# A change to a kernel

A Trainium2 kernel in raw Bass. Each change is traced through the code before it is run; then its result is given, and at the end why.

## The inputs

From the reference program:

~~~python
D_MODEL = 1024
BATCH = 1
SEQ = 512
DEPTH = 2
N_EVEN = (DEPTH + 1) // 2
N_ODD = DEPTH // 2
MLA_HEADS = 8
MLA_Q_RANK = 384
MLA_KV_RANK = 256
MLA_NOPE = 64
MLA_ROPE = 32
MLA_V = 64
MLA_QK = MLA_NOPE + MLA_ROPE
Q_BLOCK = 128
RET_HEADS = 8
RET_DK = 64
RET_DV = 64
RET_CHUNK = 128
RET_DECAY_BASE = 5.0
GLA_HEADS = 4
GLA_DK = 128
GLA_DV = 256
GLA_GATE_RANK = 16
GLA_TAU = 16.0
GLA_CHUNK = 64
D_FF = 2816
CONV_W = 3
ROPE_THETA = 10000.0
EPS = 1e-6
EVEN_SPLIT = (MLA_Q_RANK, MLA_KV_RANK, MLA_ROPE,
              RET_HEADS * RET_DK, RET_HEADS * RET_DK, RET_HEADS * RET_DV, RET_HEADS * RET_DV)
EVEN_IN = MLA_Q_RANK + MLA_KV_RANK + MLA_ROPE + 2 * RET_HEADS * RET_DK + 2 * RET_HEADS * RET_DV
EVEN_OUT = MLA_HEADS * MLA_V + RET_HEADS * RET_DV
ODD_SPLIT = (GLA_HEADS * GLA_DK, GLA_HEADS * GLA_DK, GLA_HEADS * GLA_DV, GLA_HEADS * GLA_DV,
             GLA_GATE_RANK, GLA_GATE_RANK)
ODD_OUT = GLA_HEADS * GLA_DV
D_MIX = D_MODEL
FOX_HEADS = 8
N_GROUPS = 4
def setup_inputs(seed=0):
    out = dict(first_inputs(seed))
    for name, value in second_inputs(seed + 1).items():
        if name != "x":
            out[name + "_2"] = value
    return out
def setup_inputs(seed=0):
    import zlib
    import numpy as np
    out = dict(_drawn_inputs(seed))
    spreads = {}
    factors = {'mla_q_norm': 8.0,
     'mla_kv_norm': 8.0,
     'mla_q_head_norm': 8.0,
     'mla_k_head_norm': 8.0,
     'ret_out_norm': 13.175,
     'gla_b_gate_fwd': 2.996,
     'gla_b_gate_bwd': 3.142,
     'gla_out_norm': 12.255,
     'ffn_conv_b': 2.75,
     's5_a_re_2': 64.0,
     's5_a_im_2': 31.928,
     's5_log_dt_2': 36.304,
     's5_b_re_2': 45.888,
     's5_b_im_2': 49.872,
     's5_c_re_2': 48.296,
     's5_c_im_2': 51.496,
     's5_b_glu_2': 200.0,
     'mlstm_conv_b_2': 48.455,
     'mlstm_i_bias_2': 64.0,
     'moe_b_group_2': 27.109,
     'moe_b_expert_2': 27.149,
     'ffn_norm': 4.205}
    for name, (base, spread) in spreads.items():
        noise = np.random.default_rng([zlib.crc32(name.encode()), seed]).standard_normal(out[name].shape)
        drawn = base * np.exp(spread * noise) if base else spread * noise
        out[name] = jnp.asarray(drawn.astype(out[name].dtype))
    for name, factor in factors.items():
        out[name] = (out[name] * factor).astype(out[name].dtype)
    return out
~~~

## The kernel

This version passes the check below. Parts that the changes do not touch are left out, as marked.

~~~python
from contextlib import ExitStack
import numpy as np
import concourse.bass as bass
from concourse import mybir
ALU = mybir.AluOpType
ACT = mybir.ActivationFunctionType
F32 = mybir.dt.float32
F16 = mybir.dt.float16
U32 = mybir.dt.uint32
I32 = mybir.dt.int32
AX = mybir.AxisListType.X
MUL, ADD, SUB, MAX, MIN = ALU.mult, ALU.add, ALU.subtract, ALU.max, ALU.min
S = 512
D = 1024
KT = 8
FF = 22
# ... lines 17 to 66 left out
class Sig:
    def __init__(self, sem):
        self.sem, self.n, self.at = sem, 0, {}
    def up(self, *event):
        self.n += 1
        self.at[event] = self.n
        return self.sem, 1
    def dma(self, *event):
        self.n += 16
        self.at[event] = self.n
        return self.sem, 16
    def mark(self, *event):
        self.at[event] = self.n
    def past(self, *event):
        return self.sem, self.at[event]
# ... lines 82 to 84 left out
    def past(self, *event):
        return self.sem, 0
# ... lines 87 to 94 left out
    def wait_ge(self, sem, value):
        if self.seen.get(id(sem), 0) < value:
            self.seen[id(sem)] = value
            self.e.wait_ge(sem, value)
# ... lines 99 to 106 left out
class Kernel:
    def __init__(self, nc, ins, out, ctx):
# ... lines 109 to 121 left out
        self.PB = [ctx.enter_context(nc.psum_tensor(f"PB{i}", [128, S], F32)) for i in range(8)]
# ... lines 123 to 130 left out
        self.out_d = [nc.dram_tensor(f"moe_y{i}", (16 * 128, D), F32, kind="Internal").ap() for i in range(2)]
    def sb(self, name, shape, dt=F32):
        return self.ctx.enter_context(self.nc.sbuf_tensor(name, shape, dt))
    def s(self, name):
        if name not in self.sigs:
            if name not in self.sems:
                self.sems[name] = self.ctx.enter_context(self.nc.semaphore(name))
            self.sigs[name] = self.kind(self.sems[name])
        return self.sigs[name]
# ... lines 140 to 149 left out
    def cst(self, name, p=128, a=0, n=None):
        c, w = CST[name]
        n = w if n is None else n
        return self.csts[0:p, c + a:c + a + n]
# ... lines 154 to 521 left out
def even0_pe(k, e, w):
    m, p, a, v, g = even0_tiles(k), k.s("pe_even0"), k.s("act_even0"), k.s("dve_even0"), k.s("pool_even0")
    PB = k.PB
# ... lines 525 to 579 left out
    def ret_total(i):
        w.wait_ge(*a.past("ret_square", i))
        w.wait_ge(*a.past("ret_total", i - 1) if i else v.past("rope_sin", 18))
        e.matmul(PB[6][:, :], k.cst("bd64"), m.sq, start=True, stop=True).then_inc(*p.up("ret_total", i))
# ... lines 584 to 617 left out
    def turned(what, j):
        b = 2 * (j % 2)
        w.wait_ge(*v.past(what + "row", j))
        if what == "k" and j < 2:
            w.wait_ge(*v.past("krow", 2 * j + 1))
        elif what == "k":
            w.wait_ge(*a.past("kT", j - 2, 1))
        elif j < 2:
            w.wait_ge(*a.past("kT", j + 2, 1))
        else:
            w.wait_ge(*a.past("qT", j - 2, 0))
            w.wait_ge(*v.past("qT", j - 2, 1))
        for g in range(2):
            for h in range(4):
                o = 96 * (4 * g + h)
                x = e.transpose(PB[b + g][0:96, 128 * h:128 * h + 128], m.rows[j][:, o:o + 96], k.cst("ident"))
            x.then_inc(*p.up(what + "T", j, g))
# ... lines 635 to 714 left out
def even0_act(k, e, w):
    m, p, a, v, g = even0_tiles(k), k.s("pe_even0"), k.s("act_even0"), k.s("dve_even0"), k.s("pool_even0")
    PB, H = k.PB, k.h
# ... lines 718 to 765 left out
    for t in range(8, 12):
        act_ahead(k, e, w, "w_in_even", t)
        sc = act_evac(k, e, w, "w_in_even", t)
        e.activation(m.rg[t - 8], PB[t % 4][:, :], ACT.Silu, scale=sc).then_inc(*a.up("evac", t))
# ... lines 770 to 784 left out
    def ret_total(i):
        w.wait_ge(*p.past("ret_total", i))
        e.activation(H[i], PB[6][:, :], ACT.Copy).then_inc(*a.up("ret_total", i))
    table(0)
    table(1)
    for i in range(5):
# ... lines 791 to 800 left out
        if i > 0:
# ... lines 802 to 804 left out
            e.activation(H[3 + i], PB[4 + (i - 1) % 2][:, :], ACT.Copy).then_inc(*a.up("ret_out", i - 1))
        if i == 2:
            w.wait_ge(*p.past("k_rope"))
            e.activation(m.krow.rearrange("p j e -> p (j e)"), PB[7][:, 0:128], ACT.Copy).then_inc(*a.up("k_rope"))
# ... lines 809 to 821 left out
    def turned(what, j, g):
        t0 = (0 if what == "k" else 34) + 4 * g
        w.wait_ge(*p.past(what + "T", j, g))
        w.wait_ge(*v.past("mla_cols"))
        e.activation(k.T[0:96, t0:t0 + 4, 128 * j:128 * j + 128], heads(PB[2 * (j % 2) + g][0:96, :], 4), ACT.Identity,
                     scale=m.kcol if what == "k" else m.qcol).then_inc(*a.up(what + "T", j, g))
    def values(j):
        w.wait_ge(*p.past("v", j))
        e.activation(m.v[j], PB[MLA_V[j]][:, :], ACT.Copy).then_inc(*a.up("v", j))
# ... lines 831 to 838 left out
    def mturn(n):
# ... lines 840 to 842 left out
        e.activation(m.probT[0][n % 2], PB[0][:, :], ACT.Copy).then_inc(*a.up("turn", n))
    def attended(t):
# ... lines 845 to 847 left out
        e.activation(H[t], PB[2 + t % 2][:, :], ACT.Copy).then_inc(*a.up("att", t))
# ... lines 849 to 908 left out
def even0_dve(k, e, w):
    m, p, a, v, g = even0_tiles(k), k.s("pe_even0"), k.s("act_even0"), k.s("dve_even0"), k.s("pool_even0")
    PB, H = k.PB, k.h
# ... lines 912 to 1080 left out
    def turned(j):
        w.wait_ge(*p.past("qT", j, 1))
        e.tensor_scalar(k.T[0:96, 38:42, 128 * j:128 * j + 128], heads(PB[2 * (j % 2) + 1][0:96, :], 4), m.qcol, None, MUL).then_inc(
            *v.up("qT", j, 1))
# ... lines 1085 to 1098 left out
        e.tensor_copy(m.probT[1][n % 2], PB[1][:, :]).then_inc(*v.up("turn", n))
# ... lines 1100 to 1130 left out
def even0_pool(k, e, w):
# ... lines 1132 to 1138 left out
    e.dma_start(k.wide[:, 0:2304], k.ins["w_uq"]).then_inc(*k.s("in_wq").dma("wq"))
    e.dma_start(k.wide[:, 2304:3328], k.ins["w_ukv"][:, 0:1024]).then_inc(*k.s("in_wk").dma("wk"))
    w.wait_ge(*v.past("ckv", 1))
    e.dma_start(k.flat(30, 32, 1024), k.ins["w_ukv"][:, 1024:2048]).then_inc(*k.s("in_wv").dma("wv"))
# ... lines 1143 to 1145 left out
def ffn_at(k, layer):
    class At:
        stage, before = f"ffn{layer}", ("even0", "odd0")[layer]
        up, down = f"w_up{layer}", f"w_down{layer}"
        tmp = [k.t(36 + i) for i in range(3)]
        hid = [k.t(3 + i) for i in range(FF)]
# ... lines 1152 to 1168 left out
def s5_pe(k, e, w, t):
# ... lines 1170 to 1182 left out
    if t == S5_KERN:
        w.wait_ge(*v.past("s5_out", 3))
        w.wait_ge(*a.past("s5_turn", 0))
        for c in range(4):
            for z in range(2):
                for q in range(4):
                    st = 32 * (4 * c + q)
                    out = k.PB[4][32 * q:32 * q + 32, 128 * c:128 * c + 128].rearrange("p (j o) -> p j o", j=4)
                    x = e.matmul(out, z5.bb[z][:, st:st + 32], z5.out4[z][:, :, st:st + 32], start=z == 0, stop=z == 1,
                                 skip_group_check=True)
        x.then_inc(*p.up("s5_kern"))
def s5_act(k, e, w, t):
    z5 = s5_at(k)
    a, v, p = k.s("act_ffn1"), k.s("dve_ffn1"), k.s("pe_ffn1")
    if t == 2:
# ... lines 1198 to 1203 left out
        e.activation(z5.out[1][0], z5.out[1][0], ACT.Copy, scale=-1.0).then_inc(*a.up("s5_c"))
    if t - 1 in S5_TURNS:
        s = S5_TURNS[t - 1]
        w.wait_ge(*p.past("s5_turn", s, 0))
        e.activation(z5.driveT[0][s], k.PB[4 + 2 * (s % 2)][:, :], ACT.Copy).then_inc(*a.up("s5_turn", s))
# ... lines 1209 to 1338 left out
def s5_pool(k, e, w):
    z5 = s5_at(k)
    w.wait_ge(*k.s("pe_odd0").past("total", 7))
    e.dma_start(z5.br, k.ins["s5_br"]).then_inc(*k.s("in_s5_b").dma("re"))
    e.dma_start(z5.bi, k.ins["s5_bi"]).then_inc(*k.s("in_s5_b").dma("im"))
    e.dma_start(z5.out[0][0], k.ins["s5_cr"]).then_inc(*k.s("in_s5_c").dma("re"))
    e.dma_start(z5.out[1][0], k.ins["s5_ci"]).then_inc(*k.s("in_s5_c").dma("im"))
# ... lines 1346 to 1349 left out
def ffn_pool(k, e, w, layer):
    m = ffn_at(k, layer)
    if layer:
        e.dma_start(k.wf[:, :], k.ins["w_fox_f"]).then_inc(*k.s("in_fox_f").dma("w"))
        s5_pool(k, e, w)
    for g, tiles in enumerate((range(2 * EARLY), range(2 * EARLY, 2 * FF))):
        pool_ahead(k, e, w, m.up, tiles)
        w.wait_ge(*k.s(f"dve_{m.stage}").past("sum", "hid", g))
# ... lines 1358 to 1360 left out
def ffn_pe(k, e, w, layer):
# ... lines 1362 to 1364 left out
    for t in range(2 * FF):
        if t >= 4:
            w.wait_ge(*v.past("hid" if t % 2 else "conv", t // 2 - 2))
# ... lines 1368 to 1370 left out
    def free(bank):
        w.wait_ge(*v.past("hid", FF - 1))
# ... lines 1373 to 1397 left out
def ffn_act(k, e, w, layer):
# ... lines 1399 to 1409 left out
    def hi(i):
        g = int(i >= EARLY)
        w.wait_ge(*v.past("inv", "hid", g))
        if i >= 3:
            w.wait_ge(*v.past("lo", "hid", i - 3))
        e.activation(m.hi[i], m.hid[i], ACT.Identity, scale=m.s[g]).then_inc(*a.up("hi", "hid", i))
    for t in range(2 * FF):
# ... lines 1417 to 1419 left out
        if t % 2 == 0:
            act_evac(k, e, w, m.up, t)
            w.wait_ge(*v.past("taps", t // 4))
            if i >= 3:
                w.wait_ge(*v.past("hid", i - 3))
# ... lines 1425 to 1427 left out
            e.activation(c, c, ACT.Silu).then_inc(*a.up("gate", i))
        else:
            w.wait_ge(*v.past("hid", i))
# ... lines 1431 to 1439 left out
def ffn_dve(k, e, w, layer):
# ... lines 1441 to 1449 left out
    def total(g):
        a0, a1 = ((0, EARLY), (EARLY, FF))[g]
        w.wait_ge(*k.s("act_junk").past(m.stage, "hid", a1 - 1))
        if g:
            w.wait_ge(*v.past("inv", "hid", 0))
        e.tensor_reduce(k.small[:, 288:289], k.small[:, 256 + a0:256 + a1], AX, ADD).then_inc(*v.up("sum", "hid", g))
    def scale(g):
        w.wait_ge(*k.s(f"pool_{m.stage}").past("total", "hid", g))
        scale_of(e, w, v, k.small[:, 289:290], 20, m.s[g], m.inv[g], k.small[:, 290:291], "inv", "hid", g)
    def lo(i):
        w.wait_ge(*a.past("hi", "hid", i))
        e.scalar_tensor_tensor(m.lo[i], m.hid[i], m.s[int(i >= EARLY)], m.hi[i], MUL, SUB).then_inc(*v.up("lo", "hid", i))
    for t in range(2 * FF):
# ... lines 1463 to 1486 left out
        else:
            sc = act_evac(k, e, w, m.up, t)
            w.wait_ge(*a.past("gate", i))
            e.scalar_tensor_tensor(m.hid[i], b[:, :], sc, c, MUL, MUL).then_inc(*v.up("hid", i))
# ... lines 1491 to 1501 left out
def dve_down(k, e, w, m):
    v = k.s(f"dve_{m.stage}")
    for t in range(8):
# ... lines 1505 to 1508 left out
        w.wait_ge(*v.past("inv", "hid", 1))
        e.tensor_tensor(late, inv, m.inv[1], MUL).then_inc(*v.up("late", t))
        w.wait_ge(*k.s("pe_tile").past(m.down, t, "early"))
        w.wait_ge(*k.s("dve_split").past("sc", i))
        e.scalar_tensor_tensor(out, k.PB[OUT_BANKS[t % 4]][:, :], k.tile_scale(i), out, MUL, ADD).then_inc(*v.up("early", t))
        w.wait_ge(*k.s("pe_tile").past(m.down, t))
# ... lines 1515 to 1551 left out
    return k.PB[b[0 if q in (1, 2) else 1]][:, 256 * (q // 2):256 * (q // 2) + 256]
# ... lines 1553 to 1571 left out
def odd0_pe(k, e, w):
    m, p, a, v, g = odd0_at(k), k.s("pe_odd0"), k.s("act_odd0"), k.s("dve_odd0"), k.s("pool_odd0")
    PB = k.PB
# ... lines 1575 to 1635 left out
    def state(h, n):
# ... lines 1637 to 1645 left out
        for d in range(2):
            c = n if d == 0 else 7 - n
            r0, q = 64 * (c % 2), c // 2
            e.matmul(PB[gla_state(h, n, d)][:, 0:256], m.kc[h][d][r0:r0 + 64, 128 * q:128 * q + 128],
                     m.gv[r0:r0 + 64, q, 256 * h:256 * h + 256], start=True, stop=True, skip_group_check=True).then_inc(
                *p.up("state", h, n, d))
    def inter(h, n):
# ... lines 1653 to 1655 left out
        for d in range(2):
            c = n if d == 0 else 7 - n
            r0, q = 64 * (c % 2), c // 2
            e.matmul(gla_out(k, h, q)[r0:r0 + 64, :], m.qb[h][d][:, 64 * c:64 * c + 64], m.sst[d][(n + 1) % 2], start=False,
                     stop=False, skip_group_check=True).then_inc(*p.up("inter", h, n, d))
# ... lines 1661 to 1667 left out
    for h in range(4):
        intra(h)
        for n in range(8):
# ... lines 1671 to 1677 left out
            if (h, n) == (1, 6):
# ... lines 1679 to 1681 left out
                e.matmul(PB[0][:, 0:1], k.cst("ones"), k.small[:, 288:289], start=True, stop=True).then_inc(*p.up("bound"))
# ... lines 1683 to 1711 left out
def odd0_act(k, e, w):
    m, p, a, v, g = odd0_at(k), k.s("pe_odd0"), k.s("act_odd0"), k.s("dve_odd0"), k.s("pool_odd0")
    PB, H = k.PB, k.h
# ... lines 1715 to 1717 left out
    def gate(h, s, d):
# ... lines 1719 to 1747 left out
        if s == 7:
            w.wait_ge(*p.past("T", h, d))
            e.activation(m.kc[h][d], PB[tb][:, :], ACT.Copy).then_inc(*a.up("kdn", h, d))
# ... lines 1751 to 1763 left out
    for t in range(8, 16):
        act_ahead(k, e, w, "w_odd_v", t)
        sc = act_evac(k, e, w, "w_odd_v", t)
        e.activation(m.gr[t - 8], PB[t % 4][:, :], ACT.Silu, scale=sc).then_inc(*a.up("r", t))
# ... lines 1768 to 1776 left out
    def normed_rows(h):
# ... lines 1778 to 1784 left out
        for q in range(4):
            e.activation(m.on[:, 256 * q:256 * q + 256], gla_out(k, h, q), ACT.Copy, scale=m.ss[h % 2][:, q:q + 1]).then_inc(
# ... lines 1787 to 1815 left out
    PB, H = k.PB, k.h
# ... lines 1817 to 1886 left out
                    e.tensor_copy(new, ps).then_inc(*v.up("S", h, n, d))
# ... lines 1888 to 1892 left out
                    e.scalar_tensor_tensor(new, old, m.dec[h][d][:, c:c + 1], ps, MUL, ADD).then_inc(*v.up("S", h, n, d))
# ... lines 1894 to 1912 left out
def odd0_pool(k, e, w):
    m, p, a, v, g = odd0_at(k), k.s("pe_odd0"), k.s("act_odd0"), k.s("dve_odd0"), k.s("pool_odd0")
    w.wait_ge(*v.past("lo", "norm", KT - 1))
    e.dma_start(k.flat(40, 42, 1024, 32), k.ins["w_gate"]).then_inc(*k.s("in_gate").dma("w"))
# ... lines 1917 to 1957 left out
def pe_layernorm(k, e, w, layer):
# ... lines 1959 to 1965 left out
    for i in range(KT):
        w.wait_ge(*a.past("ln_square", i))
        e.matmul(k.PB[1][:, :], k.cst("ones"), k.t(36 + i % 2), start=i == 0, stop=i == KT - 1).then_inc(*p.up("ln_sum", i))
    for n in range(2):
        for j in range(4):
            x = e.matmul(k.PB[7][32 * j:32 * j + 32, :], m.gwr[:, 4 * n + j, :], k.x[4 * n + j], start=n == 0, stop=n == 1,
                         skip_group_check=True)
# ... lines 1973 to 1977 left out
def act_layernorm(k, e, w, layer):
# ... lines 1979 to 1981 left out
    e.activation(k.t(39), k.PB[3][:, :], ACT.Copy, scale=1.0 / D).then_inc(*a.up("ln_mean"))
# ... lines 1983 to 1989 left out
def dve_layernorm(k, e, w, layer):
# ... lines 1991 to 1993 left out
    e.tensor_reduce(m.fold, k.cst("ident").rearrange("p (j e) -> p e j", j=4), AX, ADD).then_inc(*v.up("fold"))
# ... lines 1995 to 2005 left out
def pool_layernorm(k, e, w, layer, *done):
# ... lines 2007 to 2011 left out
    e.dma_start(k.T[:, 47, 0:160], k.ins[f"w_route{layer}"]).then_inc(*k.s("in_route").dma(layer))
    e.iota(m.slot.bitcast(I32), [[1, S]], base=0, channel_multiplier=0).then_inc(*g.up("slot_int"))
    w.wait_ge(*g.now())
    e.tensor_copy(m.slot, m.slot.bitcast(I32)).then_inc(*g.up("slot"))
    e.iota(m.num.bitcast(I32), [[1, NE]], base=0, channel_multiplier=0).then_inc(*g.up("num_int"))
    e.iota(m.tok.bitcast(I32), [[128, 4]], base=0, channel_multiplier=1).then_inc(*g.up("tok_int"))
    e.memset(m.fresh, 1.0).then_inc(*g.up("fresh", 0))
    e.memset(m.fresh64, 1.0).then_inc(*g.up("fresh", 1))
    e.memset(m.one16, 1.0).then_inc(*g.up("one16"))
    e.memset(m.gwr, 0.0).then_inc(*g.up("gain_route_zero"))
    w.wait_ge(*g.now())
    e.tensor_copy(m.num, m.num.bitcast(I32)).then_inc(*g.up("num_copy"))
    e.tensor_copy(m.tok, m.tok.bitcast(I32)).then_inc(*g.up("tok"))
    e.memset(by4(m.fresh)[:, :, 0:1], 0.0).then_inc(*g.up("fresh", 2))
    e.memset(by4(m.fresh64)[:, :, 0:1], 0.0).then_inc(*g.up("fresh", 3))
    w.wait_ge(*g.now())
    e.tensor_scalar(m.tok16, m.tok, -2048.0, None, ADD).then_inc(*g.up("tok16"))
    e.tensor_scalar(m.own, m.num, 64.0, -1.0, MUL, ADD).then_inc(*g.up("own"))
    w.wait_ge(*k.s("in_route").past(layer))
    e.tensor_tensor(m.gwr[:, :, 0:20], m.wr, k.col("lng", 8 * row, n=8).unsqueeze(2).to_broadcast([128, 8, 20]), MUL).then_inc(
        *g.up("gain_route"))
    w.wait_ge(*a.past("ln_rstd"))
    w.wait_ge(*p.past("parts"))
    for i in range(4, KT):
        e.tensor_tensor(k.x[i], k.x[i], k.t(38), MUL).then_inc(*g.up("ln_scale", i))
# ... lines 2037 to 2074 left out
        turn = [(k.t(21), k.t(22)), (k.t(28), k.t(33)), (k.t(12), k.t(13)), (k.t(23), k.t(40))]
# ... lines 2076 to 2095 left out
def even1_sp(k, e, w):
# ... lines 2097 to 2101 left out
    for h in range(8):
# ... lines 2103 to 2107 left out
        j, r = h % 2, slice(64 * (h % 2), 64 * (h % 2) + 64)
        if h >= 2:
            w.wait_ge(*p.past("score", h - 2, 3))
        e.dma_start(m.qT[j][0:64, :], m.fq[h // 2][r, :]).then_inc(*k.s(f"in_head{j}").dma(h, "q"))
        e.dma_start(m.kT[j][0:64, :], m.fk[h // 2][r, :]).then_inc(*k.s(f"in_head{j}").dma(h, "k"))
        e.dma_start(m.kT[j][64:65, :], m.cum[h:h + 1, :]).then_inc(*k.s(f"in_head{j}").dma(h))
# ... lines 2114 to 2120 left out
def even1_pe(k, e, w):
    m, z5 = even1_at(k), s5_at(k)
    p, a, v, g = k.s("pe_even1"), k.s("act_even1"), k.s("dve_even1"), k.s("pool_even1")
    PB = k.PB
# ... lines 2125 to 2134 left out
    def drive(z):
# ... lines 2136 to 2141 left out
        for c in range(4):
            for s in range(4):
                for q in range(4):
                    rows = slice(32 * q, 32 * q + 32)
# ... lines 2146 to 2157 left out
    def score(h, i):
# ... lines 2159 to 2164 left out
        e.matmul(b[:, 0:n], m.qT[h % 2][0:65, 128 * i:n], m.kT[h % 2][0:65, 0:n], start=True, stop=False, skip_group_check=True)
        e.matmul(b[:, 128 * i:n], k.cst("nident"), k.cst("maskn"), start=False, stop=True, skip_group_check=True).then_inc(
            *p.up("score", h, i))
    def turn(h, i):
        w.wait_ge(*a.past("prob", h, i))
        if h == 0 and i < 2:
            w.wait_ge(*a.past("s5_x", 1, 2))
            w.wait_ge(*a.past("rows", 3))
        else:
            o = (h, i - 2) if i >= 2 else (h - 1, i + 2)
            w.wait_ge(*(v if o[0] in DVE_TURNS else a).past("turn", *o))
        for j in range(i + 1):
            x = e.transpose(PB[FOX_TURN[i % 2]][:, 128 * j:128 * j + 128], m.prob[i][:, 128 * j:128 * j + 128],
                            k.cst("ident"))
        x.then_inc(*p.up("turn", h, i))
# ... lines 2180 to 2194 left out
    def observe(c):
        w.wait_ge(*v.past(*(("y", c - 1) if c else ("s5_x", 1, 3))))
        for j in range(4):
            for q in range(4):
                rows = slice(32 * q, 32 * q + 32)
                o = 128 * c + 32 * j
                e.matmul(PB[7][rows, 128 * j:S], z5.kern[rows, o:o + 32], m.u[c][rows, 0:S - 128 * j], start=j == 0, stop=False,
                         skip_group_check=True)
# ... lines 2203 to 2236 left out
        if bank in FOX_OUT:
            w.wait_ge(*v.past("divide", 6 + FOX_OUT.index(bank)))
        elif bank in FOX_TURN:
# ... lines 2240 to 2260 left out
def even1_act(k, e, w):
    m, z5 = even1_at(k), s5_at(k)
    p, a, v, g = k.s("pe_even1"), k.s("act_even1"), k.s("dve_even1"), k.s("pool_even1")
    PB = k.PB
# ... lines 2265 to 2273 left out
    def s5_x(z):
        for q in (0, 2):
            w.wait_ge(*p.past("s5_x", z))
            e.activation(z5.w[z][q], PB[4 + q][:, :], ACT.Copy).then_inc(*a.up("s5_x", z, q))
    def grow(i):
        w.wait_ge(*v.past("lo", "x", KT - 1))
        w.wait_ge(*p.past("fox_f"))
        for j in (i, i + 1):
            e.activation(k.x[j], k.x[j], ACT.Copy, scale=ALPHA).then_inc(*a.up("grow", j))
# ... lines 2283 to 2326 left out
    def turn(h, i):
        w.wait_ge(*p.past("turn", h, i))
        if h or i >= 2:
            w.wait_ge(*p.past("value", *((h, i - 2) if i >= 2 else (h - 1, i + 2))))
        else:
            w.wait_ge(*v.past("s5_state", 2))
        n = 128 * i + 128
        e.activation(m.probT[i % 2][:, 0:n], PB[FOX_TURN[i % 2]][:, 0:n], ACT.Copy).then_inc(*a.up("turn", h, i))
    def back(t):
        w.wait_ge(*p.past("back", t))
        e.activation(m.mix[t], PB[FOX_BACK][:, :], ACT.Copy).then_inc(*a.up("back", t))
# ... lines 2338 to 2387 left out
def even1_dve(k, e, w):
    m, z5 = even1_at(k), s5_at(k)
    p, a, v, g = k.s("pe_even1"), k.s("act_even1"), k.s("dve_even1"), k.s("pool_even1")
    PB = k.PB
# ... lines 2392 to 2420 left out
    def states(q):
        w.wait_ge(*v.past("state_in", q))
        for z in range(2):
            x = z5.w[z][q]
            for c in range(4):
                cc, st = slice(128 * c, 128 * c + 128), 4 * c + q
# ... lines 2427 to 2429 left out
    def angle(q):
        co, si = z5.turn[q]
        w.wait_ge(*k.s("dve_ffn1").past("s5_f4"))
        e.tensor_tensor(by_step(si), k.cst("ramp").unsqueeze(1).to_broadcast([128, 4, 128]),
# ... lines 2434 to 2473 left out
    def turn(h, i):
        w.wait_ge(*p.past("turn", h, i))
        w.wait_ge(*p.past("value", *((h, i - 2) if i >= 2 else (h - 1, i + 2))))
        n = 128 * i + 128
        e.tensor_copy(m.probT[i % 2][:, 0:n], PB[FOX_TURN[i % 2]][:, 0:n]).then_inc(*v.up("turn", h, i))
# ... lines 2479 to 2540 left out
def even1_pool(k, e, w):
# ... lines 2542 to 2550 left out
    pool_ahead(k, e, w, "w_in_even_2", range(16))
    pool_sum(k, e, w, place("w_out_even_2", 0)[0])
    w.wait_ge(*v.past("sum", "mix"))
    e.partition_all_reduce(m.totals, m.sums, 128, bass.bass_isa.ReduceOp.add).then_inc(*g.up("total", "mix"))
# ... lines 2555 to 2561 stand in the diff
NEVER = 1e4
LAST_OUT = ("w_out_even_2", "w_out_odd_2")
def moe_slots(k, layer):
    i = place(LAST_OUT[layer], 7)[0]
    gu = [k.flat(8 * j, 8 * j + 8, 4096) for j in range(3)]
    dn = [k.flat(24 + 4 * j, 28 + 4 * j, 2048) for j in range(3)]
    gu.append(k.WS[:, i % 2, :, :].rearrange("p h n -> p (h n)").bitcast(F32))
    dn.append(k.raw[:, (i + 1) % 2, 0:2048])
    return gu, dn
def slot(n, u):
    return 2 * (n % 2) + u
def experts(n):
    return (2 * ORDER[n], 2 * ORDER[n] + 1) if ORDER[n] < NE // 2 else None
def sp_moe_up(k, e, w, layer, n, u):
    s, x = slot(n, u), experts(n)[u]
    e.dma_start(moe_slots(k, layer)[0][s], k.ins[f"moe_up{layer}"][128 * x:128 * x + 128, :]).then_inc(
        *k.s(f"in_up{s}").dma(layer, n))
def sp_moe_down(k, e, w, layer, n, u):
    s, x = slot(n, u), experts(n)[u]
    e.dma_start(moe_slots(k, layer)[1][s], k.ins[f"moe_down{layer}"][128 * x:128 * x + 128, :]).then_inc(
        *k.s(f"in_down{s}").dma(layer, n))
# ... lines 2583 to 2594 left out
def moe_at(k, layer):
    class At:
        stage, row = f"moe{layer}", 2 * layer + 1
        gu, dn = moe_slots(k, layer)
        xg = [k.flat(36 + 2 * i, 38 + 2 * i, 1024) for i in range(2)]
        xT = [k.flat(40 + 2 * i, 42 + 2 * i, 1024) for i in range(2)]
        hid, sl, hT = ([k.T[:, t, 256 * i:256 * i + 256] for i in range(2)] for t in (44, 45, 46))
        wr = k.T[:, 47, 0:160].rearrange("p (k e) -> p k e", k=8)
        slot = k.t(48)
# ... lines 2604 to 2606 left out
        yst = [k.X[:, 4 + 2 * i:6 + 2 * i, :].rearrange("p a b -> p (a b)") for i in range(2)]
# ... lines 2608 to 2610 left out
        both = k.T[:, 49, 194:258].rearrange("p (q e) -> p q e", q=4)
# ... lines 2612 to 2617 left out
        before = k.T[:, 46, 384:448].rearrange("p (q e) -> p q e", q=4)
        fresh, cum = k.T[:, 47, 400:416], k.T[:, 47, 416:432]
        own, fresh64 = k.T[:, 47, 432:448], k.T[:, 47, 448:512]
        cmp_ = k.T[:, 45, 0:16 * (NU - NE)].rearrange("p (b e) -> p b e", b=NU - NE)
# ... lines 2622 to 2624 left out
        pos_i, w_i, x_i = (k.small[:, o:o + n].bitcast(U32) for o, n in ((256, 8), (264, NU - NE), (288, NB)))
# ... lines 2626 to 2635 left out
def moe_sp(k, e, w, layer):
    m = moe_at(k, layer)
    p, a, v = (k.s(f"{n}_{m.stage}") for n in ("pe", "act", "dve"))
    for q in range(4):
        w.wait_ge(*a.past("row", q, 1))
        e.dma_start(k.rows_d[layer][128 * q:128 * q + 128, :], m.xrow[:, q, :]).then_inc(*k.s(f"out_row{q}").dma(layer))
    for n in range(NB):
        if n + 2 < NB and experts(n + 2):
# ... lines 2644 to 2646 left out
        if n > 0:
            sp_moe_out(k, e, w, layer, n - 1)
            if n + 1 < NB and experts(n + 1):
                w.wait_ge(*p.past("down", n - 1))
                for u in range(2):
                    sp_moe_down(k, e, w, layer, n + 1, u)
    sp_moe_out(k, e, w, layer, NB - 1)
    w.wait_ge(*p.past("down", NB - 1))
    sp_load(k, e, w, place(LAST_OUT[layer], 7)[0] + 3)
def sp_moe_out(k, e, w, layer, b):
    m = moe_at(k, layer)
# ... lines 2658 to 2664 stand in the diff
    PB = k.PB
    def row(q, half):
        if half:
            w.wait_ge(*a.past("row", q, 0))
        for i in range(4):
            w.wait_ge(*a.past("x_in", 4 * half + i))
            x = e.transpose(PB[q][:, 128 * i:128 * i + 128], k.x[4 * half + i][:, 128 * q:128 * q + 128], k.cst("ident"))
# ... lines 2672 to 2675 left out
    e.matmul(m.upto, k.cst("causal"), m.both.rearrange("p q e -> p (q e)"), start=True, stop=False, skip_group_check=True)
    w.wait_ge(*v.past("before", 3))
    e.matmul(m.upto[:, 16:64], k.cst("ones"), m.before[:, 0:3, :].rearrange("p q e -> p (q e)"), start=False, stop=True,
             skip_group_check=True)
    e.matmul(m.all_, k.cst("ones"), m.before[:, 3, :], start=True, stop=True, skip_group_check=True).then_inc(*p.up("count"))
    for q in range(4):
        row(q, 1)
    def ids(r, b0, b1):
        w.wait_ge(*v.past("match", r, 7, 128 if b1 - b0 == 1 else S))
        for b in range(b0, b1):
            c = 128 * (b - 4 * r)
            for i in range(8):
                x = e.matmul(PB[7][:, b:b + 1], m.onehot[:, i, c:c + 128], m.tok16[:, i % 4:i % 4 + 1], start=i == 0,
                             stop=i == 7, skip_group_check=True)
        x.then_inc(*p.up("ids", b1))
    def turn(b):
        w.wait_ge(*k.s(f"in_x{b % 2}").past(layer, b))
        for half in range(2):
            if b:
                w.wait_ge(*(v if half else a).past("turn", b - 1))
            else:
                w.wait_ge(*a.past("row", 3, 1))
            for i in range(4):
# ... lines 2699 to 2704 stand in the diff
        w.wait_ge(*a.past("turn", b))
        w.wait_ge(*v.past("turn", b))
        if b >= 2:
            w.wait_ge(*v.past("hid", b - 2))
        for c in range(KT):
            for u in range(2):
                r = slice(64 * u, 64 * u + 64)
                x = e.matmul(PB[2 + b % 2][r, :], m.xT[b % 2][:, 128 * c + 64 * u:128 * c + 64 * u + 64],
                             m.gu[slot(b, u)][:, 512 * c:512 * c + 512], start=c == 0, stop=c == KT - 1,
                             skip_group_check=True)
        x.then_inc(*p.up("up", b))
    def turn_hid(b):
        w.wait_ge(*v.past("hid", b))
        if b:
            w.wait_ge(*v.past("hT", b - 1))
        for c in range(2):
            x = e.transpose(PB[4][:, 128 * c:128 * c + 128], m.hid[b % 2][:, 128 * c:128 * c + 128], k.cst("ident"))
        x.then_inc(*p.up("turn_hid", b))
    def down(b):
        w.wait_ge(*v.past("hT", b))
        for u in range(2):
            w.wait_ge(*k.s(f"in_down{slot(b, u)}" if experts(b) else f"in_more_down{slot(b, u)}").past(layer, b))
        for half in range(2):
            if b:
                w.wait_ge(*(v if half else a).past("down", b - 1))
            for c in range(2):
                n = 1024 * c + 512 * half
                for u in range(2):
                    r = slice(64 * u, 64 * u + 64)
                    x = e.matmul(PB[5 + half][r, :], m.hT[b % 2][:, 128 * c + 64 * u:128 * c + 64 * u + 64],
                                 m.dn[slot(b, u)][:, n:n + 512], start=c == 0, stop=c == 1, skip_group_check=True)
            x.then_inc(*p.up("down", b, half))
        p.mark("down", b)
    ids(0, 0, 1)
    w.wait_ge(*a.past("row", 3, 1))
    pe_warm(k, e, PB[0][:, 0:128], 8)
# ... lines 2741 to 2757 stand in the diff
        if q:
            pe_warm(k, e, PB[0][:, 384:512], 5)
        w.wait_ge(*v.past("z", q))
        for i in range(KT):
            e.transpose(PB[i][:, 128 * q:128 * q + 128], m.z[q][:, 128 * i:128 * i + 128], k.cst("ident")).then_inc(
                *p.up("out", q, i))
def moe_act(k, e, w, layer):
    m = moe_at(k, layer)
    p, a, v, g = (k.s(f"{n}_{m.stage}") for n in ("pe", "act", "dve", "pool"))
    PB = k.PB
    for half in range(2):
# ... lines 2769 to 2772 left out
        for q in range(4):
            w.wait_ge(*p.past("row", q, half))
            e.activation(m.xrow[:, q, 512 * half:512 * half + 512], PB[q][:, :], ACT.Copy).then_inc(*a.up("row", q, half))
    w.wait_ge(*v.past("less", 0))
    e.activation(m.less, m.less, ACT.Exp).then_inc(*a.up("exp", 0))
    w.wait_ge(*v.past("less", 1))
    e.activation(m.den, m.den, ACT.Exp).then_inc(*a.up("exp", 1))
    e.preload_act_table_set(SIN_SILU)
    def turn(b):
        w.wait_ge(*p.past("turn", b, 0))
        if b >= 2:
            w.wait_ge(*p.past("up", b - 2))
        e.activation(m.xT[b % 2][:, 0:512], PB[0][:, :], ACT.Copy).then_inc(*a.up("turn", b))
    def down(b):
        w.wait_ge(*p.past("down", b, 0))
# ... lines 2788 to 2805 stand in the diff
        e.activation(m.y[2 * q], m.y[2 * q], ACT.Identity, scale=m.w1[:, q:q + 1]).then_inc(*a.up("weigh", q))
    weigh(0)
    for q in range(4):
        if q < 3:
            weigh(q + 1)
        w.wait_ge(*v.past("sum", q))
        e.activation(m.neg[:, q:q + 1], m.mu[:, q:q + 1], ACT.Copy, scale=-1.0 / D).then_inc(*a.up("mean", q))
# ... lines 2813 to 2820 left out
    for j in range(2):
        w.wait_ge(*k.s(f"out_y{j}").past(layer, NB - 1 - (NB - 1 - j) % 2))
# ... lines 2823 to 2830 left out
def moe_dve(k, e, w, layer):
    m = moe_at(k, layer)
    p, a, v, g = (k.s(f"{n}_{m.stage}") for n in ("pe", "act", "dve", "pool"))
    PB = k.PB
# ... lines 2835 to 2862 left out
    e.tensor_tensor(m.both, pairs[0], pairs[1], ADD).then_inc(*v.up("both"))
    w.wait_ge(*v.now())
    e.tensor_tensor(m.before[:, 1, :], m.both[:, 0, :], m.both[:, 1, :], ADD).then_inc(*v.up("before", 1))
    e.tensor_copy(m.before[:, 0, :], m.both[:, 0, :]).then_inc(*v.up("before", 0))
    w.wait_ge(*v.now())
    e.tensor_tensor(m.before[:, 2, :], m.before[:, 1, :], m.both[:, 2, :], ADD).then_inc(*v.up("before", 2))
    w.wait_ge(*v.now())
    e.tensor_tensor(m.before[:, 3, :], m.before[:, 2, :], m.both[:, 3, :], ADD).then_inc(*v.up("before", 3))
# ... lines 2871 to 2903 left out
    def match(r, k0, k1, c0=0, c1=S):
        if r:
            w.wait_ge(*p.past("ids", 4 * {3: 0, 1: 3, 2: 1}[r] + 4))
        else:
            w.wait_ge(*p.past("row", 3, 0))
        for i in range(k0, k1):
# ... lines 2910 to 2912 left out
            e.tensor_scalar(m.onehot[:, i, c0:c1], m.slot[:, c0:c1], (m.rel if r else m.pos)[:, i:i + 1], None,
                            ALU.is_equal).then_inc(*v.up("match", r, i, c1))
    def ids(b0, b1):
        w.wait_ge(*p.past("ids", b1))
        e.tensor_scalar(m.x_i[:, b0:b1], PB[7][:, b0:b1], 2048.0, None, ADD).then_inc(*v.up("ids", b0))
        for b in range(b0, b1):
            v.mark("ids", b)
    def turn(b):
        w.wait_ge(*p.past("turn", b, 1))
        if b >= 2:
            w.wait_ge(*p.past("up", b - 2))
        e.tensor_copy(m.xT[b % 2][:, 512:1024], PB[1][:, :]).then_inc(*v.up("turn", b))
    def down(b):
        w.wait_ge(*p.past("down", b, 1))
        if b >= 2:
            w.wait_ge(*k.s(f"out_y{b % 2}").past(layer, b - 2))
        e.tensor_copy(m.yst[b % 2][:, 512:1024], PB[6][:, :]).then_inc(*v.up("down", b))
    match(0, 0, 8, 0, 128)
    ids(0, 1)
    match(0, 0, 8, 128)
    ids(1, 4)
    for b in range(NU - NE):
# ... lines 2935 to 2942 left out
    w.wait_ge(*a.past("exp", 1))
    e.tensor_reduce(m.many, by4(m.less), AX, ADD).then_inc(*v.up("many"))
    w.wait_ge(*v.now())
    e.scalar_tensor_tensor(m.w1, m.den, 1.0, m.many, ADD, MUL).then_inc(*v.up("weight", 0))
    w.wait_ge(*v.now())
# ... lines 2948 to 2974 stand in the diff
        w.wait_ge(*v.now())
        e.tensor_scalar(m.z[q], m.z[q], m.neg[:, q:q + 1], m.var[:, q:q + 1], ADD, MUL).then_inc(*v.up("z", q))
    for q in range(4):
        a0, a1 = m.y[2 * q], m.y[2 * q + 1]
        w.wait_ge(*k.s(f"in_y{2 * q + 1}").past(layer))
# ... lines 2980 to 2987 left out
    for j in range(2):
        w.wait_ge(*k.s(f"out_y{j}").past(layer, NB - 1 - (NB - 1 - j) % 2))
# ... lines 2990 to 3003 left out
def moe_pool(k, e, w, layer):
    m = moe_at(k, layer)
    p, a, v, g = (k.s(f"{n}_{m.stage}") for n in ("pe", "act", "dve", "pool"))
    def load_x(b):
        if b < NB:
            w.wait_ge(*v.past("ids", ORDER[b]))
# ... lines 3010 to 3013 left out
            at = bass.IndirectOffsetOnAxis(m.x_i[:, ORDER[b]:ORDER[b] + 1], 0)
            e.indirect_dma_start(m.xg[b % 2], None, k.rows_d[layer], at, bounds_check=S - 1, oob_is_err=False).then_inc(
                *k.s(f"in_x{b % 2}").dma(layer, b))
    load_x(0)
    load_x(1)
    def more(n, u):
        return bass.IndirectOffsetOnAxis(m.w_i[:, 2 * ORDER[n] - NE + u:2 * ORDER[n] - NE + u + 1], 0)
    for b in range(NB):
        load_x(b + 2)
# ... lines 3023 to 3035 stand in the diff
    w.wait_ge(*v.past("pos_i"))
    w.wait_ge(*p.past("down", NB - 1))
    for j in range(2):
        w.wait_ge(*k.s(f"out_y{j}").past(layer, NB - 1 - (NB - 1 - j) % 2))
    for q in range(4):
        for i in range(2):
            at = bass.IndirectOffsetOnAxis(m.pos_i[:, 4 * i + q:4 * i + q + 1], 0)
            e.indirect_dma_start(m.y[2 * q + i], None, k.out_d[layer], at).then_inc(*k.s(f"in_y{2 * q + i}").dma(layer))
# ... lines 3044 to 3073 left out
def odd1_pe(k, e, w):
    m, p, a, v, g = odd1_at(k), k.s("pe_odd1"), k.s("act_odd1"), k.s("dve_odd1"), k.s("pool_odd1")
    PB = k.PB
# ... lines 3077 to 3096 left out
    for j in range(4):
        x = e.transpose(PB[5][:, 8 * j:8 * j + 8], m.a_[:, 128 * j:128 * j + 128], k.cst("ident", 8, 0, 8))
# ... lines 3099 to 3107 left out
    def value(n):
# ... lines 3109 to 3116 left out
        e.matmul(b[:, lo:S], m.vv[:, j, 128 * h:128 * h + 128], st[:, lo:S], start=j == 0, stop=j == 3,
                 skip_group_check=True).then_inc(*p.up("value", n))
    def den(n):
# ... lines 3120 to 3126 left out
        e.matmul(PB[5][0:n_rows, 0:128], k.cst("oh20", 128, 19 - r, n_rows), m.acc[h % 2][:, 128 * j:128 * j + 128],
                 start=r == 0, stop=r == n_rows - 1, skip_group_check=True).then_inc(*p.up("den", n))
# ... lines 3129 to 3157 left out
def odd1_act(k, e, w):
    m, p, a, v, g = odd1_at(k), k.s("pe_odd1"), k.s("act_odd1"), k.s("dve_odd1"), k.s("pool_odd1")
    PB, name = k.PB, "w_in_odd_2"
    def silu(t):
        w.wait_ge(*v.past("conv", t, 2))
        e.activation(m.qk[t], m.qk[t], ACT.Silu).then_inc(*a.up("qk", t))
# ... lines 3164 to 3198 left out
    for n in range(32):
# ... lines 3200 to 3211 left out
        if j == 3:
            e.activation(k.x[h], k.x[h], ACT.Copy, scale=ALPHA).then_inc(*a.up("grow", h))
# ... lines 3214 to 3223 left out
def odd1_dve(k, e, w):
    m, p, a, v, g = odd1_at(k), k.s("pe_odd1"), k.s("act_odd1"), k.s("dve_odd1"), k.s("pool_odd1")
    PB, name = k.PB, "w_in_odd_2"
# ... lines 3227 to 3246 left out
    e.tensor_scalar(m.mask, k.cst("causal"), -NEVER, NEVER, MUL, ADD).then_inc(*v.up("mask"))
# ... lines 3248 to 3332 left out
def odd1_pool(k, e, w):
# ... lines 3334 to 3336 left out
    e.dma_start(k.flat(41, 42, 512), k.ins["w_mgate"]).then_inc(*k.s("in_mgate").dma("w"))
# ... lines 3338 to 3342 left out
    e.dma_start(k.gate_d[0:8, :], m.mx).then_inc(*k.s("out_mx").dma("odd1"))
    pool_ahead(k, e, w, name, range(20, 24))
    w.wait_ge(*k.s("out_mx").past("odd1"))
    e.dma_start(k.T[:, 42:50, :], k.gate_d[0:8, :].partition_broadcast(128)).then_inc(*k.s("in_mx").dma("odd1"))
    pool_ahead(k, e, w, name, range(24, 29))
    w.wait_ge(*a.past("en"))
    e.dma_start(k.gate_d[8:16, :], m.en).then_inc(*k.s("out_en").dma("odd1"))
    pool_ahead(k, e, w, name, range(29, 32))
    w.wait_ge(*k.s("out_en").past("odd1"))
    for i, (h0, h1) in enumerate(((8, 8 + EARLY_HEADS), (8 + EARLY_HEADS, 16))):
        e.dma_start(m.floor[i], k.gate_d[h0:h1, :].rearrange("h (j c) -> (h j) c", j=4)).then_inc(*k.s(f"in_floor{i}").dma("odd1"))
    w.wait_ge(*k.s("pe_tile").past(name, 31))
    e.dma_start(m.sel, k.ins["sel20"]).then_inc(*k.s("in_sel").dma("odd1"))
# ... lines 3356 to 3358 left out
def finish_sp(k, e, w):
    out = k.out.rearrange("(t p) s -> p t s", p=128)
    sig = k.s("out_x")
    for i in range(0, KT, 2):
        w.wait_ge(*k.s("act_moe1").past("x", i))
        w.wait_ge(*k.s("dve_moe1").past("x", i + 1))
        e.dma_start(out[:, i:i + 2, :], k.X[:, i:i + 2, :]).then_inc(*sig.dma(i))
# ... lines 3366 to 3489 left out
def layout(**a):
# ... lines 3491 to 3563 left out
    for l in range(2):
        up = a["ffn_w_up"][l]
# ... lines 3566 to 3569 left out
        up = np.concatenate([a["moe_w_gate_2"][l], a["moe_w_up_2"][l]], 2).reshape(16, 8, 128, 512)
        out[f"moe_up{l}"] = np.ascontiguousarray(up.transpose(0, 2, 1, 3)).reshape(16 * 128, 4096)
        down = a["moe_w_down_2"][l].reshape(16, 2, 128, 1024)
# ... lines 3573 to 3607 left out
~~~

## The check

Each version is built for the chip and then run in the instruction-level simulator with its race detector on. The run must end, and the outputs must be finite and agree with the reference within bounds. A version can fail by a data race, a semaphore race, a deadlock, NaN or inf, wrong values, a read of memory that it has not written, or a refusal by the build. The simulator fills memory that was never written with NaN and refuses most reads of bytes that still belong to an earlier tile.

## Change 1, to the kernel above

~~~diff
--- before.py
+++ after.py
@@ -2555,7 +2555,8 @@
     pool_ahead(k, e, w, "w_out_even_2", range(8))
     pool_layernorm(k, e, w, 0, p.past("back", 3), v.past("lo", "mix", KT - 1))
 NE, NU, NB = 16, 32, 16
-ORDER = (0, 1, 2, 15, 3, 4, 14, 5, 6, 13, 7, 8, 12, 9, 11, 10)
+ORDER = (0, 1, 2, 14, 3, 4, 13, 5, 6, 12, 7, 8, 11, 9, 10, 15)
+LONE = NB - 1
 IDS_AFTER = {1: 3, 3: 1, 5: 2}
 MIXER = ("even1", "odd1")
 FAR = 1e30
@@ -2658,7 +2659,12 @@
     w.wait_ge(*k.s(f"act_{m.stage}").past("down", b))
     w.wait_ge(*k.s(f"dve_{m.stage}").past("down", b))
     o = 128 * ORDER[b]
-    e.dma_start(k.out_d[layer][o:o + 128, :], m.yst[b % 2]).then_inc(*k.s(f"out_y{b % 2}").dma(layer, b))
+    if b == LONE:
+        for u in range(2):
+            e.dma_start(k.out_d[layer][o:o + 64, 512 * u:512 * u + 512], m.yst[b % 2][64 * u:64 * u + 64, 0:512]).then_inc(
+                *k.s(f"out_y{b % 2}").dma(layer, b))
+    else:
+        e.dma_start(k.out_d[layer][o:o + 128, :], m.yst[b % 2]).then_inc(*k.s(f"out_y{b % 2}").dma(layer, b))
 def moe_pe(k, e, w, layer):
     m = moe_at(k, layer)
     p, a, v, g = (k.s(f"{n}_{m.stage}") for n in ("pe", "act", "dve", "pool"))
@@ -2699,6 +2705,35 @@
                 c = 512 * half + 128 * i
                 x = e.transpose(PB[half][:, 128 * i:128 * i + 128], m.xg[b % 2][:, c:c + 128], k.cst("ident"))
             x.then_inc(*p.up("turn", b, half))
+    def up_lone():
+        b, s = LONE, slot(LONE, 0)
+        w.wait_ge(*k.s(f"in_more_up{s}").past(layer, b))
+        w.wait_ge(*a.past("turn", b))
+        w.wait_ge(*v.past("turn", b))
+        w.wait_ge(*v.past("hid", b - 2))
+        for c in range(KT):
+            gate_up = m.gu[s][:, 512 * c:512 * c + 512].rearrange("p (g h n) -> p h g n", g=2, h=2)
+            for u in range(2):
+                r = slice(64 * u, 64 * u + 64)
+                x = e.matmul(PB[2 + b % 2][r, 0:256], m.xT[b % 2][:, 128 * c:128 * c + 64], gate_up[:, u, :, :], start=c == 0,
+                             stop=c == KT - 1, skip_group_check=True)
+        x.then_inc(*p.up("up", b))
+    def turn_hid_lone():
+        b = LONE
+        w.wait_ge(*v.past("hid", b))
+        w.wait_ge(*v.past("hT", b - 1))
+        e.transpose(PB[4][:, 0:128], m.hid[b % 2][:, 0:128], k.cst("ident")).then_inc(*p.up("turn_hid", b))
+    def down_lone():
+        b, s = LONE, slot(LONE, 0)
+        w.wait_ge(*v.past("hT", b))
+        w.wait_ge(*k.s(f"in_more_down{s}").past(layer, b))
+        w.wait_ge(*a.past("down", b - 1))
+        for c in range(2):
+            for u in range(2):
+                r, n = slice(64 * u, 64 * u + 64), 1024 * c + 512 * u
+                x = e.matmul(PB[5][r, :], m.hT[b % 2][:, 64 * c:64 * c + 64], m.dn[s][:, n:n + 512], start=c == 0, stop=c == 1,
+                             skip_group_check=True)
+        x.then_inc(*p.up("down", b))
     def up(b):
         for u in range(2):
             w.wait_ge(*k.s(f"in_up{slot(b, u)}" if experts(b) else f"in_more_up{slot(b, u)}").past(layer, b))
@@ -2741,17 +2776,19 @@
     ids(0, 1, 4)
     pe_warm(k, e, PB[0][:, 0:128], 18)
     turn(0)
-    for b in range(NB):
+    for b in range(LONE):
         up(b)
         if b in IDS_AFTER:
             r = IDS_AFTER[b]
             ids(r, 4 * r, 4 * r + 4)
-        if b + 1 < NB:
-            turn(b + 1)
+        turn(b + 1)
         if b > 0:
             down(b - 1)
         turn_hid(b)
-    down(NB - 1)
+    up_lone()
+    down(LONE - 1)
+    turn_hid_lone()
+    down_lone()
     w.wait_ge(*v.past("sum", 0))
     pe_warm(k, e, PB[0][:, 384:512], 16)
     for q in range(4):
@@ -2788,18 +2825,25 @@
         if b >= 2:
             w.wait_ge(*k.s(f"out_y{b % 2}").past(layer, b - 2))
         e.activation(m.yst[b % 2][:, 0:512], PB[5][:, :], ACT.Copy).then_inc(*a.up("down", b))
-    turn(0)
-    for b in range(NB):
+    def silu(b, n):
         w.wait_ge(*p.past("up", b))
         if b >= 2:
             w.wait_ge(*v.past("hid", b - 2))
-        e.activation(m.sl[b % 2], PB[2 + b % 2][:, 0:256], ACT.Silu).then_inc(*a.up("silu", b))
-        if b + 1 < NB:
-            turn(b + 1)
+        e.activation(m.sl[b % 2][:, 0:n], PB[2 + b % 2][:, 0:n], ACT.Silu).then_inc(*a.up("silu", b))
+    def down_lone():
+        w.wait_ge(*p.past("down", LONE))
+        w.wait_ge(*k.s(f"out_y{LONE % 2}").past(layer, LONE - 2))
+        e.activation(m.yst[LONE % 2][:, 0:256], PB[5][:, 0:256], ACT.Copy).then_inc(*a.up("down", LONE))
+    turn(0)
+    for b in range(LONE):
+        silu(b, 256)
+        turn(b + 1)
         if b > 0:
             down(b - 1)
+    silu(LONE, 128)
+    down(LONE - 1)
     e.preload_act_table_set(ROOT)
-    down(NB - 1)
+    down_lone()
     def weigh(q):
         w.wait_ge(*k.s(f"in_y{2 * q}").past(layer))
         w.wait_ge(*v.past("weights"))
@@ -2948,27 +2992,37 @@
     e.reciprocal(m.w1, m.w1).then_inc(*v.up("weight", 1))
     w.wait_ge(*v.now())
     e.tensor_tensor(m.w2, m.w1, m.den, MUL).then_inc(*v.up("weights"))
-    for b in range(NB):
+    def hid(b, n):
         w.wait_ge(*p.past("up", b))
         w.wait_ge(*a.past("silu", b))
         if b >= 2:
             w.wait_ge(*p.past("turn_hid", b - 2))
-        e.tensor_tensor(m.hid[b % 2], m.sl[b % 2], PB[2 + b % 2][:, 256:512], MUL).then_inc(*v.up("hid", b))
-        if b in IDS_AFTER:
-            ids(4 * IDS_AFTER[b], 4 * IDS_AFTER[b] + 4)
-        if b + 1 < NB:
-            turn(b + 1)
-        if b > 0:
-            down(b - 1)
+        e.tensor_tensor(m.hid[b % 2][:, 0:n], m.sl[b % 2][:, 0:n], PB[2 + b % 2][:, n:2 * n], MUL).then_inc(*v.up("hid", b))
+    def turned(b, n):
         w.wait_ge(*p.past("turn_hid", b))
         if b >= 2:
             w.wait_ge(*p.past("down", b - 2))
-        e.tensor_copy(m.hT[b % 2], PB[4][:, 0:256]).then_inc(*v.up("hT", b))
+        e.tensor_copy(m.hT[b % 2][:, 0:n], PB[4][:, 0:n]).then_inc(*v.up("hT", b))
+    def down_lone():
+        w.wait_ge(*p.past("down", LONE))
+        w.wait_ge(*k.s(f"out_y{LONE % 2}").past(layer, LONE - 2))
+        e.tensor_copy(m.yst[LONE % 2][:, 256:512], PB[5][:, 256:512]).then_inc(*v.up("down", LONE))
+    for b in range(LONE):
+        hid(b, 256)
+        if b in IDS_AFTER:
+            ids(4 * IDS_AFTER[b], 4 * IDS_AFTER[b] + 4)
+        turn(b + 1)
+        if b > 0:
+            down(b - 1)
+        turned(b, 256)
         if b == 0:
             match(3, 0, 8)
         elif b < 5:
             match((b + 1) // 2, 4 * ((b + 1) % 2), 4 * ((b + 1) % 2) + 4)
-    down(NB - 1)
+    hid(LONE, 128)
+    down(LONE - 1)
+    turned(LONE, 128)
+    down_lone()
     def normed(q):
         w.wait_ge(*a.past("root", q))
         e.reciprocal(m.var[:, q:q + 1], m.var[:, q:q + 1]).then_inc(*v.up("rstd", q))
@@ -3023,13 +3077,13 @@
         if b + 2 < NB and not experts(b + 2):
             w.wait_ge(*v.past("w_i"))
             w.wait_ge(*p.past("up", b))
-            for u in range(2):
+            for u in range(1 if b + 2 == LONE else 2):
                 s = slot(b + 2, u)
                 e.indirect_dma_start(m.gu[s], None, k.ins[f"moe_up{layer}"], more(b + 2, u), bounds_check=128 * NE - 1,
                                      oob_is_err=False).then_inc(*k.s(f"in_more_up{s}").dma(layer, b + 2))
         if b and b + 1 < NB and not experts(b + 1):
             w.wait_ge(*p.past("down", b - 1))
-            for u in range(2):
+            for u in range(1 if b + 1 == LONE else 2):
                 s = slot(b + 1, u)
                 e.indirect_dma_start(m.dn[s], None, k.ins[f"moe_down{layer}"], more(b + 1, u), bounds_check=128 * NE - 1,
                                      oob_is_err=False).then_inc(*k.s(f"in_more_down{s}").dma(layer, b + 1))
~~~

### Trace

1. The diff, hunk by hunk.
- `ORDER` is permuted so that pair 15 is last; `LONE = 15`.
- `sp_moe_out`: block 15 goes out as two 64-row DMAs from `yst[1]`, both on `out_y1`.
- `moe_pe` gains `up_lone` (`PB[3]`, `gu[2]`, `xT[1]`), `turn_hid_lone` (`PB[4]`, `hid[1]`) and `down_lone` (`PB[5]`, `hT[1]`, `dn[2]`).
- The PE loop stops at 15 and is followed by the lone calls.
- `moe_act`: `silu(b, n)` and a `down_lone` reading `PB[5][:, 0:256]`.
- `moe_dve`: `hid(b, n)`, `turned(b, n)` and a `down_lone` reading `PB[5][:, 256:512]`.
- `moe_pool`: one weight gather instead of two for block 15, on `in_more_up2` and `in_more_down2`.

2. May unit 31 be dropped? There are 512 tokens with two picks each, so 1024 rows in units of 64. Each of 16 experts owns one unit. The extra units number at most the sum of floor((n_e - 1)/64) over used experts, at most (1024 - 16)/64 = 15.75 with all 16 used. With only two experts of 512 the sum is 7 + 7 = 14. So at most 15 extras exist, units 16 to 30, and unit 31 stays empty. `ORDER[15]` is 15, so u = 0 is unit 30: the gather column is `2 * 15 - 16 + 0` = 14 of 16. Rows 1984 to 2047 of `out_d` remain unwritten, but no token has a position there.

3. Does the new order break the schedule of identifiers or weights? `experts(n)` is a pair when `ORDER[n] < 8`. The other positions are 3, 6, 9, 11, 12, 13, 14, 15 in the old order, and in the new one (14, 13, 12, 8, 11, 9, 10, 15) they are the same. Pool's `load_x(3)` at b = 1 needs id 14, from `IDS_AFTER[1] = 3`. `load_x(5)` at b = 3 needs id 4, from `IDS_AFTER[3] = 1`. `load_x(11)` at b = 9 needs id 8, made after b = 5. No wait turns round on itself.

4. `up_lone`. Slot(15, 0) = 2. The wait on `in_more_up2` past (layer, 15) covers the single gather, issued after `p.past("up", 13)`. `layout` concatenates gate and up to 512 columns per chunk, so `(g h n)` with g = 2, h = 2 gives n = 128, and `gate_up[:, u]` holds gate half u, then up half u: 256 elements. The output `PB[3][r, 0:256]` has 256 too. The operand has two free dims against one in the output, while the printed `s5_kern` matmul gives both three dims; whether the builder insists on that is not settled by printed lines, and the element order agrees. The stationary `xT[1][:, 128c:128c+64]` is unit 30's tokens. Rows 0:64 and 64:128 are different quadrants, so by the Trainium skill's page on PSUM the two `start` flags do not clear each other's bits. The last readers of `PB[3]` were silu(13) and hid(13); `v.past("hid", 13)` covers both because hid waits on silu.

5. Hidden part. `silu(15, 128)` fills `sl[1][:, 0:128]` from gate columns, and `hid(15, 128)` multiplies by `PB[3][:, 128:256]`, the up columns. For b < 15, n = 256 gives the old `256:512`. `hid` waits `a.past("silu", 15)`, so the two engines take bank 3 in turn. The transpose gives `PB[4][:, 0:128]` with columns 64c to 64c + 63 holding hidden chunk c. `turn_hid_lone` waits `hT` 14, the last reader of bank 4. `turned(15, 128)` waits `p.past("down", 13)` before overwriting `hT[1]`. All of these close.

6. `down_lone` on PE. Operands `hT[1][:, 64c:64c+64]` and `dn[2][:, 1024c + 512u : +512]` accumulate over c into `PB[5][64u:64u+64, :]`, output column half u. The wait `a.past("down", 14)` covers ACT's earlier read of `PB[5]`. DVE read `PB[6]` for ordinary blocks, so no other reader of bank 5 is outstanding. The final `p.up("down", 15)` carries the event that SP and Pool wait on. Arithmetic and wiring agree.

7. The evacuation of that bank. ACT's lines are:
`w.wait_ge(*p.past("down", LONE))`, the wait on `out_y1` past (layer, 13), then `e.activation(m.yst[LONE % 2][:, 0:256], PB[5][:, 0:256], ...)`.
DVE's lines are the same two waits, then `e.tensor_copy(m.yst[LONE % 2][:, 256:512], PB[5][:, 256:512])`.
Does anything order these two reads? ACT before it runs silu(15), `down(14)` and a table load; DVE runs hid(15), `down(14)` and `turned(15)`. Neither lone wait names the other engine's `("down", LONE)` event. The matmul group that both wait on needs `hT` 15, so DVE's `turned(15)` is over by then, and it needs `a.past("down", 14)`, so ACT's copy is over too. Both engines are released by the same last matmul, apart from any remaining table load. The two column ranges are disjoint, but both lie in the one 2 KiB bank, 512 fp32 per partition, and both cover all four quadrants.

8. Is a pair of reads a conflict? The Trainium skill's PSUM page says that two engines on the same bank and quadrant at once collide, ACT reads against VectorE reads included and disjoint columns included; the hardware does not arbitrate and readers get wrong data. The ordinary blocks avoid this: `down` uses `PB[5]` on ACT and `PB[6]` on DVE, and `turn` uses `PB[0]` and `PB[1]`. The new split halves one bank by columns, with no semaphore between the readers. Step 7 therefore ends in a bank conflict.

9. Remaining places. `yst[1]` is free after `out_y1` past (layer, 13). SP waits both engines' `("down", 15)` and sends rows 64u:64u+64, columns 0:512 to output columns `512 * u`, matching step 6. Both DMAs add 16 to `out_y1` under one event, so `past(layer, 15)` is the full 32 and no printed wait sits between. The earlier DMA of block 13 was already awaited before either engine wrote. `in_more_up3` and `in_more_down3` simply lose one increment, with no waiter for block 15. The table load before ACT's lone copy does not order that copy with DVE's.

10. Weighing: the mathematics, unit bound, weight slots, DMA counts and handovers close. The open shape question in step 4 is minor. The conflict of ACT and DVE on `PB[5]` in both `down_lone` evacuations is unordered on every schedule and arises first in layer 0. The forecast is a failure as a race, a PSUM bank conflict.

Verdict before the run: it fails with a data race (chance of passing: 15 in 100).

### Result

The version failed with a data race.

~~~text
PsumBankConflict: PSUM bank conflict (core 0): DVE READ(PB5) and the earlier Activation READ(PB5) both use PSUM bank 5, partitions 0-31, and nothing orders them: the earlier instruction is Activation instruction #1298 and engine DVE is only synchronized with Activation instructions through #1297.
Prior Instruction I-13923 : ACT Activation wait:S[out_y1]>=112 out=[dt.float32@X_set+3072:[[4096, 128], [1, 256]]] in=[dt.float32@PB5_set:[[512, 128], [1, 256]], 0, 1, 0] func=ActivationFunctionType.Copy  update:S[act_moe0]++1
Current Instruction I-18486 : DVE TensorCopy wait:S[out_y1]>=112 out=[dt.float32@X_set+3328:[[4096, 128], [1, 256]]] in=[dt.float32@PB5_set+256:[[512, 128], [1, 256]]]  update:S[dve_moe0]++1
~~~

## Trying a fix

Steps 7 and 8 found it: DVE's `PB5_set+256` copy and Activation instruction #1298 meet in bank 5, while DVE is synchronized only through #1297. A repair must order the two reads; DVE waiting for `a.past("down", LONE)` does so without altering the matmul layout.

~~~diff
--- before.py
+++ after.py
@@ -3007,4 +3007,5 @@
         w.wait_ge(*p.past("down", LONE))
         w.wait_ge(*k.s(f"out_y{LONE % 2}").past(layer, LONE - 2))
+        w.wait_ge(*a.past("down", LONE))
         e.tensor_copy(m.yst[LONE % 2][:, 256:512], PB[5][:, 256:512]).then_inc(*v.up("down", LONE))
     for b in range(LONE):
~~~

DVE now reads `PB[5]` only after ACT's lone copy has completed. That copy waits for PE's `("down", 15)` and `out_y1`, neither of which needs DVE's lone copy, so no cycle closes. No count or slot changes. The remaining risk is a fault the stop concealed, in the two-part output DMA, the gathers from `out_d`, or layer 1; the printed handovers and the arithmetic of unit 30 speak for a pass. Chance of passing: 86 in 100.

The patched version passed the check.

The pass confirms that the added wait cures the conflict. It does not show how the patched version behaves on a chip, where it was not run. DVE's lone copy can no longer overlap ACT's. The sentence "A repair must order the two reads" above is too strong: reading the two halves from different banks or quadrants would also do, for instance `PB[5][0:64, :]` on ACT and `PB[5][64:128, :]` on DVE.

## Why change 1 failed

The Trainium skill's PSUM page gives the rule: two engines on one bank and quadrant collide, reads against reads and disjoint columns included. Where such reads overlap in time, that page says that the chip raises an error and that the readers mostly get wrong data, so the fault would matter on a chip too (not run).

The trace in hindsight. Steps 7 and 8 decided it, and both hold.

The doubt in step 4 is settled for the builder: the failing program was built and ran to this point, and the patched version keeps `gate_up` and passed. Step 2 rests partly on left-out lines, since the code that numbers the extra units and forms `pos_i` is not printed. The failing run stopped before Pool's gathers from `out_d`. The patched version leaves rows 1984 to 2047 unwritten by these stores and still passed, which agrees with step 2 for the inputs of the check; it does not prove the bound for others.

To carry over. When the evacuation of one PSUM tile is divided between ScalarE and VectorE, check that the parts lie in different banks or different 32-partition quadrants, or that a wait orders them; disjoint columns of one bank do not suffice, even for two reads.
